# A change to a kernel

A Trainium2 kernel in Tile. Each change is traced through the code before it is run; then its result is given, and at the end why.

## The inputs

From the reference program:

~~~python
D_MODEL = 1024
BATCH = 1
SEQ = 512
DEPTH = 2
DN_HEADS = 8
DN_HEAD_DIM = 128
DN_WIDTH = DN_HEADS * DN_HEAD_DIM
DN_CONV = 4
DN_CHUNK = 64
DA_HEADS = 12
DA_HEAD_DIM = 64
DA_WIDTH = DA_HEADS * DA_HEAD_DIM
DA_PATTERNS = ((128, 1), (512, 4), (2048, 16))
DA_BLOCK = 128
ALIBI_MAX_EXP = 8.0
D_FF = 2816
MACARON_WEIGHT = 0.5
NORM_EPS = 1e-6
N_ADA = 9
IN_SPLITS = (3 * DN_WIDTH, DN_WIDTH, DN_HEADS, DN_HEADS,
             DA_WIDTH, DA_WIDTH, DA_WIDTH, D_MODEL, D_MODEL)
IN_COLS = 3 * DN_WIDTH + DN_WIDTH + 2 * DN_HEADS + 3 * DA_WIDTH + 2 * D_MODEL
kernel_name = "hybrid_deltanet_dilated_attn_macaron_adaln"
_drawn_inputs = setup_inputs
def setup_inputs(seed: int = 0) -> dict:
    key = jax.random.key(seed)
    ks = jax.random.split(key, 24)
    f32 = jnp.float32
    D = D_MODEL
    def nrm(k, shape, scale):
        return jax.random.normal(k, shape, f32) * scale
    x = nrm(ks[0], (BATCH, SEQ, D), 1.0)
    c = nrm(ks[1], (BATCH, D), 1.0)
    ada_w = nrm(ks[2], (DEPTH, D, N_ADA * D), 0.5 * D ** -0.5)
    ada_b = nrm(ks[3], (DEPTH, N_ADA * D), 0.02)
    ln_ffn1 = 1.0 + nrm(ks[4], (DEPTH, D), 0.02)
    ln_mix = 1.0 + nrm(ks[5], (DEPTH, D), 0.02)
    ln_ffn2 = 1.0 + nrm(ks[6], (DEPTH, D), 0.02)
    ffn1_wg = nrm(ks[7], (DEPTH, D, D_FF), D ** -0.5)
    ffn1_wu = nrm(ks[8], (DEPTH, D, D_FF), D ** -0.5)
    ffn1_wd = nrm(ks[9], (DEPTH, D_FF, D), D_FF ** -0.5)
    w_in = nrm(ks[10], (DEPTH, D, IN_COLS), D ** -0.5)
    conv_w = nrm(ks[11], (DEPTH, DN_CONV, 3 * DN_WIDTH), DN_CONV ** -0.5)
    a_log = jnp.log(jax.random.uniform(ks[12], (DEPTH, DN_HEADS), f32, 1.0, 16.0))
    dt = jnp.exp(jax.random.uniform(ks[13], (DEPTH, DN_HEADS), f32,
                                    math.log(1e-3), math.log(1e-1)))
    dt_bias = dt + jnp.log(-jnp.expm1(-dt))
    dn_norm = 1.0 + nrm(ks[14], (DEPTH, DN_HEAD_DIM), 0.02)
    w_a = nrm(ks[15], (DEPTH, DN_WIDTH, D), DN_WIDTH ** -0.5)
    w_b = nrm(ks[16], (DEPTH, DA_WIDTH, D), DA_WIDTH ** -0.5)
    w_o = nrm(ks[17], (DEPTH, D, D), D ** -0.5)
    ffn2_wg = nrm(ks[18], (DEPTH, D, D_FF), D ** -0.5)
    ffn2_wu = nrm(ks[19], (DEPTH, D, D_FF), D ** -0.5)
    ffn2_wd = nrm(ks[20], (DEPTH, D_FF, D), D_FF ** -0.5)
    final_norm = 1.0 + nrm(ks[21], (D,), 0.02)
    return {"x": x, "c": c, "ada_w": ada_w, "ada_b": ada_b,
            "ln_ffn1": ln_ffn1, "ln_mix": ln_mix, "ln_ffn2": ln_ffn2,
            "ffn1_wg": ffn1_wg, "ffn1_wu": ffn1_wu, "ffn1_wd": ffn1_wd,
            "w_in": w_in, "conv_w": conv_w, "a_log": a_log, "dt_bias": dt_bias,
            "dn_norm": dn_norm, "w_a": w_a, "w_b": w_b, "w_o": w_o,
            "ffn2_wg": ffn2_wg, "ffn2_wu": ffn2_wu, "ffn2_wd": ffn2_wd,
            "final_norm": final_norm}
def setup_inputs(seed=0):
    import zlib
    import numpy as np
    out = dict(_drawn_inputs(seed))
    spreads = {}
    factors = {'ln_ffn1': 8.0, 'ln_mix': 8.0, 'ln_ffn2': 8.0, 'dn_norm': 8.0, 'final_norm': 2.75}
    for name, (base, spread) in spreads.items():
        noise = np.random.default_rng([zlib.crc32(name.encode()), seed]).standard_normal(out[name].shape)
        drawn = base * np.exp(spread * noise) if base else spread * noise
        out[name] = __import__('jax').numpy.asarray(drawn.astype(out[name].dtype))
    for name, factor in factors.items():
        out[name] = (out[name] * factor).astype(out[name].dtype)
    return out
~~~

## The kernel

This version passes the check below. Parts that the changes do not touch are left out, as marked.

~~~python
import math
from contextlib import ExitStack
import concourse.bass as bass
import concourse.tile as tile
from concourse import mybir
from concourse._compat import with_exitstack
F32 = mybir.dt.float32
F32R = mybir.dt.float32r
I32 = mybir.dt.int32
AF = mybir.ActivationFunctionType
OP = mybir.AluOpType
AX = mybir.AxisListType
PSUM = bass.MemoryType.PSUM
DRAM = bass.MemoryType.DRAM
L = 2
D = 1024
S = 512
NF = 8
FF = 22
NT = 4
DH = 8
EPS = 1e-6
JOIN = (2, 1, 1, 1, 1, 1, 1, 0)
TAIL = 4
LAT, MARGIN = 150, 200
SUMS, SPREAD = 24, 54
NBIG = 84
AHEAD = 1.75
CHUNKS = ((0, 6), (6, 12), (12, 16), (16, 22))
T_BA = -1
T_DA = 32
T_GA = 50
T_GB = 58
MIX = ([("head", i) for i in range(4)] + [("pair", 0), ("pair", 1), ("head", 4), ("pair", 2), ("head", 5),
                                          ("pair", 3), ("head", 6), ("pair", 4), ("head", 7), ("pair", 5)])
def ffn_order(first):
    seq = [("gu", i) for i in range(first)]
    nxt = first
    for ci, (lo, hi) in enumerate(CHUNKS):
        while nxt < min(hi + 1, FF):
            seq.append(("pair", nxt))
            nxt += 2
        seq.append(("down", ci))
    return seq
def first_gu(l, f):
    return 6 if (l, f) == (0, 0) else 4
@with_exitstack
def trunk(ctx: ExitStack, tc: tile.TileContext, x, c, ada_w, ada_b, ln, w_gu, w_dn, w_in, w_ba, conv_w,
# ... lines 49 to 51 left out
    const = ctx.enter_context(tc.tile_pool(name="const", bufs=1))
    wp = ctx.enter_context(tc.tile_pool(name="wp", bufs=1))
    bigp = ctx.enter_context(tc.tile_pool(name="bigp", bufs=NBIG))
    dnp = ctx.enter_context(tc.tile_pool(name="dnp", bufs=1))
    sp = ctx.enter_context(tc.tile_pool(name="sp", bufs=2))
    psp = ctx.enter_context(tc.tile_pool(name="psp", bufs=8, space=PSUM))
    drp = ctx.enter_context(tc.tile_pool(name="drp", bufs=2, space=DRAM))
    uid = [0]
    def nm(s):
        uid[0] += 1
        return f"{s}_{uid[0]}"
    def big(s, shape=(128, 512), dt=F32):
        return bigp.tile(list(shape), dt, name=nm(s), tag="big")
    def bank(s, shape=(128, 512)):
        return psp.tile(list(shape), F32, name=nm(s), tag="ps")
    def small(s, shape, dt=F32, bufs=2):
        return sp.tile(list(shape), dt, name=nm(s), tag=s, bufs=bufs)
    clock, ready = {"S": 0.0, "D": 0.0}, {}
    est = {"mark": 0.0}
    PRICE = {"V": (66, 1.042), "A": (93, 0.83), "P": (150, 2.1)}
    class Engine:
        def __init__(self, key, engine):
            self.key, self.engine = key, engine
            clock[key] = 0.0
# ... lines 76 to 99 left out
    V, A, P, T = (Engine(k_, e_) for k_, e_ in zip("VAPT", (nc.vector, nc.scalar, nc.gpsimd, nc.tensor)))
    def load(out, in_):
        clock["S"] = max(clock["S"], clock["T"], ready.get(in_.tensor.name, 0.0) + LAT) + 475
        clock["D"] = max(clock["D"], clock["S"] + 650) + 4 * math.prod(out.shape) / 360
        ready[out.tensor.name] = clock["D"] + 500
        est["mark"] = max(est["mark"], clock["D"] + 500)
        nc.sync.dma_start(out=out, in_=in_)
    cm = const.tile([128, 4, 128], F32, name="cm")
    triu, after, ident, onesm = (cm[:, i, :] for i in range(4))
    caT = [None, None]
    h = [big("h") for k in range(NF)]
    sel = const.tile([128, 16], F32, name="sel")
    after_r = const.tile([128, 128], F32R, name="after_r")
    lnt = const.tile([128, 3 * L, NF], F32, name="lnt")
    fin = const.tile([128, NF], F32, name="fin")
    adab = const.tile([128, L, 72], F32, name="adab")
    mod = const.tile([128, L, 72], F32, name="mod")
    acc2 = const.tile([128, L, 72, 2], F32, name="acc2")
    cw = const.tile([128, L, 24, 4], F32, name="cw")
    dnn = const.tile([128, L], F32, name="dnn")
    alog = const.tile([128, L, DH], F32, name="alog")
    dtb = const.tile([128, L, DH], F32, name="dtb")
# ... lines 122 to 124 left out
    def c_load():
        for i in range(2):
            caT[i] = big("ca")
            nc.sync.dma_start(out=caT[i], in_=bass.AP(tensor=c.tensor, offset=c.offset + 512 * i,
                                                      ap=[[0, 128], [1, 512]]))
    def c_silu():
        for i in range(2):
            t = big("ct")
            A.activation(out=t, in_=caT[i], func=AF.Tanh, scale=0.5)
            V.scalar_tensor_tensor(out=caT[i], in0=t, scalar=1.0, in1=caT[i], op0=OP.add, op1=OP.mult)
# ... lines 135 to 156 left out
    def run(lane, gen):
        lanes[lane].append([gen, 0.0])
    def tick():
        for n in lanes:
            step(n)
        ada_tick()
    def drain(*names):
        while any(lanes[n] for n in names):
            t = clock["T"]
            for n in lanes:
                step(n)
            if clock["T"] == t:
                clock["T"] += 100
# ... lines 170 to 208 left out
    st = {"load": 0, "split": 0, "use": 0, "ahead": 3, "lead": 0, "raw": 4}
    raws, splits, sums, pend = {}, {}, {}, []
    ADD_AGE = 3
    def w_load():
# ... lines 213 to 218 left out
        if narrow:
            raws[n] = wp.tile([128, nk, 32], F32, name=nm("wb"), tag="wb", bufs=1)
# ... lines 221 to 239 left out
    def w_add(age=0):
        while pend and pend[0][0] >= age:
            _, out, src = pend.pop(0)
            nc.gpsimd.dma_start(out=out, in_=src, accum_op=OP.add)
        for p in pend:
            p[0] += 1
    def weight(job):
        return 4 if job[1] is None else 1
    def halves(r):
        wh, wl = big("wh", (128, r.shape[1], 128), F32R), big("wl", (128, r.shape[1], 128), F32R)
        A.activation(out=wh, in_=r, func=AF.Copy)
        V.tensor_tensor(out=wl, in0=r, in1=wh.bitcast(F32), op=OP.subtract)
        return wh, wl
    def w_sums(n):
        while st["load"] <= n + 1:
            w_load()
        w_add()
        (a11, a12), (s1, a22) = (raws[i] for i in (n, n + 1))
        s2, s4 = (big(f"ws{i}", (128, 4, 128)) for i in (2, 4))
        P.tensor_tensor(out=s2, in0=s1, in1=a11, op=OP.add)
        P.tensor_tensor(out=s4, in0=a12, in1=s2, op=OP.add)
        sums[n] = [s1, s2, *sums[n], s4]
# ... lines 262 to 268 left out
        for n_, j_ in jobs[st["split"]:st["split"] + 4]:
# ... lines 270 to 292 left out
    def w_fill():
        while len(raws) < st["raw"] and st["load"] < len(units):
            w_load()
    def w_ahead(lead):
        while st["split"] < len(jobs) and st["lead"] < lead:
            w_split()
    def w_get(key, ahead=None, part=None):
        job = jobs[st["use"]]
        ahead = st["ahead"] if ahead is None else ahead
        assert units[job[0]][0] == key and job[1] == part, (units[job[0]][0], key, job, part)
        while st["split"] <= st["use"]:
            if ahead < 0:
                break
            w_split()
        st["use"] += 1
        st["lead"] -= weight(job)
        w_ahead(4 * ahead)
        return splits.pop(job)
    Q = 3
    def mm_list(lst, q=Q):
        for i, (ps, lhsT, rhs, start, stop) in enumerate(lst):
            T.matmul(ps, lhsT=lhsT, rhs=rhs, start=start, stop=stop, skip_group_check=q != Q)
            if i % q == q - 1:
                tick()
    def passes(w, xs, ks, sl=slice(0, S)):
        return ([(w[k][0], xs[k][0][:, sl]) for k in ks] + [(w[k][1], xs[k][0][:, sl]) for k in ks]
                + [(w[k][0], xs[k][1][:, sl]) for k in ks])
    def dense(key, xs):
        w = w_get(key)
        ps = bank("mm")
        lst = passes(w, xs, range(len(xs)))
        mm_list([(ps, a, b, i == 0, i == len(lst) - 1) for i, (a, b) in enumerate(lst)])
        return ps
    def dense_pair(keys, us, ts):
        X, Y, Z = bank("mX"), bank("mY"), bank("mZ")
# ... lines 328 to 330 left out
        def b(k0, sl):
            return [(us[k][0][:, sl], us[k][1][:, sl]) for k in range(k0, k0 + 4)]
        def copy(out, ps):
            A.activation(out=out, in_=ps[:, lo], func=AF.Copy)
        def add(out, ps):
            V.tensor_tensor(out=out, in0=ps[:, lo], in1=out, op=OP.add)
        def copy_add(out, ps):
            copy(c3, ps)
            V.tensor_tensor(out=out, in0=c3, in1=out, op=OP.add)
# ... lines 340 to 349 left out
        return c1, c2
    def dense_late(keys, xs):
        ws = [w_get(k_) for k_ in keys]
        pss = [bank("mm") for _ in keys]
        n = len(xs) - 1
        for w, ps in zip(ws, pss):
            lst = passes(w, xs, range(n))
            mm_list([(ps, a, b, i == 0, False) for i, (a, b) in enumerate(lst)])
        for w, ps in zip(ws, pss):
            lst = passes(w, xs, [n])
            mm_list([(ps, a, b, False, i == 2) for i, (a, b) in enumerate(lst)])
        return pss
# ... lines 362 to 374 left out
    NADA = 4
    def ada_load():
        n = ada["load"]
        if n < len(ada_seq):
            l, col, i = ada_seq[n]
            r = big("ad")
            load(out=r, in_=ada_w[l, col][:, 512 * i:512 * i + 512])
            ada_raw[n] = r
            ada["load"] += 1
    def ada_step(split=False):
        n = ada["pos"]
        while ada["load"] < min(n + (NADA if ada["rate"] > 0 else 1), ada["stop"]):
# ... lines 387 to 397 left out
    def ada_tick():
        if ada["rate"] <= 0 or ada["pos"] >= ada["stop"]:
            return
        ada["cnt"] += ada["rate"]
        while ada["cnt"] >= 1 and ada["pos"] < ada["stop"]:
            ada["cnt"] -= 1
            ada_step()
    def ada_need(l, g):
        sl = slice(8 * g, 8 * g + 8)
        last = max(i for i, (l_, c_, _) in enumerate(ada_seq) if l_ == l and sl.start <= c_ < sl.stop)
        while ada["pos"] <= last:
            ada_step()
        m = mod[:, l, sl]
        V.tensor_tensor(out=m, in0=acc2[:, l, sl, 0], in1=acc2[:, l, sl, 1], op=OP.add)
        V.tensor_tensor(out=m, in0=m, in1=adab[:, l, sl], op=OP.add)
        return m
# ... lines 414 to 424 left out
        for _ in range(iters):
# ... lines 426 to 437 left out
    def rsqrt_small(E, v, n, s):
        for y in rsqrt_ops(E, v, n, s):
            pass
        return y
    nacc = {}
    HALF = [slice(0, 256), slice(256, 512)]
    def norm_sq(k, sl=slice(0, S)):
        if k == 0:
            nacc["t"] = big("acc")
        sq = nacc["t"] if k == 0 else big("sq")
        A.activation(out=sq[:, sl], in_=h[k][:, sl], func=AF.Square)
        def add():
            if k:
                V.tensor_tensor(out=nacc["t"][:, sl], in0=nacc["t"][:, sl], in1=sq[:, sl], op=OP.add)
        return add
    def norm_acc(k, adds):
        adds.append(norm_sq(k))
        if len(adds) > 1:
            adds.pop(0)()
    class Norm:
        def __init__(self, t0, n):
            self.t0, self.n, self.acc = t0, n, nacc["t"]
        def sums(self):
            self.ps = bank("ns")
            self.b = self.ps[:, :128 * self.n] if self.n < NT else bank("nb")
            c0 = 128 * self.n if self.n < NT else 0
            for i in range(self.n):
                t = self.t0 + i
                T.matmul(self.ps[:, c0 + i:c0 + i + 1], lhsT=self.acc[:, 128 * t:128 * t + 128],
                         rhs=onesm[:, 0:1], start=True, stop=True)
            self.src = self.ps[:, c0:c0 + self.n]
        def newton(self):
            v = small("nv", [128, self.n])
            V.tensor_scalar(out=v, in0=self.src, scalar1=1.0 / D, scalar2=EPS, op0=OP.mult, op1=OP.add)
            yield
            it = rsqrt_ops(V, v, self.n, "nr")
            for y in it:
                self.r = y
                yield
        def spread(self):
            for i in range(self.n):
                T.matmul(self.b[:, 128 * i:128 * i + 128], lhsT=self.r[:, i:i + 1].to_broadcast([128, 128]),
                         rhs=ident, start=True, stop=True)
    def gains(l, i):
        sh, sc = ada_need(l, 3 * i), ada_need(l, 3 * i + 1)
        G = small("G", [128, NF], bufs=4)
        V.scalar_tensor_tensor(out=G, in0=sc, scalar=1.0, in1=lnt[:, 3 * l + i, :], op0=OP.add, op1=OP.mult)
        return G, sh
    def u_ops(k, u, sl, b, G, sh, y=None):
        n = sl.stop - sl.start
        y1, y = big("y1"), big("y")[:, :n] if y is None else y[:, sl]
        V.tensor_tensor(out=y1[:, :n], in0=h[k][:, sl], in1=b, op=OP.mult)
        A.activation(out=u[0][:, sl], in_=y1[:, :n], func=AF.Identity, scale=G, bias=sh)
        P.tensor_scalar(out=y, in0=y1[:, :n], scalar1=G, scalar2=sh, op0=OP.mult, op1=OP.add)
        def low():
            V.tensor_tensor(out=u[1][:, sl], in0=y, in1=u[0][:, sl].bitcast(F32), op=OP.subtract)
        return y, low
    def halves_sums(ys):
        lo, hi = HALF
        h12 = dnp.tile([128, 4, 2, 256], F32R, name=nm("th"), tag="MT")
        l12 = dnp.tile([128, 4, 2, 256], F32R, name=nm("tl"), tag="W")
        h34 = [dnp.tile([128, 2, 2, 256], F32R, name=nm("th"), tag=t_) for t_ in ("bt", "R")]
        ts = [[None] * 4 for _ in range(4)]
        l34 = [None] * 4
        def make(k0):
            for k in range(k0, 4, 2):
# ... lines 504 to 507 left out
                E = (P, V)[k0]
# ... lines 509 to 524 left out
    def pull(gen, n=1):
        for _ in range(n):
            next(gen, None)
    def tail(keys, xs, gt, nxt, Gs, adds):
        o0 = NF - len(keys)
        ws = [w_get(k_, ahead=len(keys) - 1 - i) for i, k_ in enumerate(keys)]
# ... lines 531 to 533 left out
        def mms(j, hf):
            lst = passes(ws[j], xs, range(nk), HALF[hf])
            return [(pss[j][:, HALF[hf]], a, b, i == 0, i == len(lst) - 1) for i, (a, b) in enumerate(lst)]
        def upd(j, hf):
            o, sl = o0 + j, HALF[hf]
            V.scalar_tensor_tensor(out=h[o][:, sl], in0=pss[j][:, sl], scalar=gt[:, o:o + 1], in1=h[o][:, sl],
                                   op0=OP.mult, op1=OP.add)
            return norm_sq(o, sl)
# ... lines 542 to 551 left out
        def to(pos):
            nonlocal at
            mm_list(rest[at:pos])
            at = pos
# ... lines 556 to 566 left out
        def scaled(E, k, hf):
            z = zs[4 * hf + k // 2][:, k % 2, :]
            if E is A:
                A.activation(out=z, in_=h[k][:, HALF[hf]], func=AF.Copy, scale=fin[:, k:k + 1])
            else:
                E.tensor_scalar(out=z, in0=h[k][:, HALF[hf]], scalar1=fin[:, k:k + 1], scalar2=None, op0=OP.mult)
        def result(k, b, hf):
            z = zs[4 * hf + k // 2]
            V.tensor_tensor(out=z, in0=z, in1=b[:, None, :].to_broadcast([128, 2, 256]), op=OP.mult)
            nc.sync.dma_start(out=out[k:k + 2, :, HALF[hf]].rearrange("k p s -> p k s"), in_=z)
# ... lines 577 to 604 left out
        us = [(big("uh", dt=F32R), big("ul", dt=F32R)) for _ in range(NF)]
        narrow = [k_[0] == "in" and k_[2] == T_BA for k_ in nxt[2]]
        ys = {}
        yt = [big("y") for _ in range(NF)] if not any(narrow) else [None] * NF
        def first(k, hf):
            for w, p, thin in zip(nws, pn, narrow):
                if thin:
                    for j in range(k - 3, k + 1) if k % 4 == 3 else ():
                        c = slice(32 * (j % 4), 32 * (j % 4) + 32)
                        T.matmul(p[c, HALF[hf]], lhsT=w[:, j, :], rhs=ys.pop(j),
                                 start=j < 4, stop=j >= 4)
                else:
                    for part in range(2):
                        T.matmul(p[:, HALF[hf]], lhsT=w[k][part], rhs=us[k][0][:, HALF[hf]],
                                 start=k == 0 and part == 0, stop=False)
        def late(hf):
            return [(p[:, HALF[hf]], w[k][0], us[k][1][:, HALF[hf]], False, k == NF - 1)
                    for w, p, thin in zip(nws, pn, narrow) if not thin for k in range(NF)]
        def uo(k, hf):
            ys[k], low = u_ops(k, us[k], HALF[hf], (n0, n1)[hf].b, G[:, k:k + 1], sh[:, k:k + 1], yt[k])
            return low
        g1 = n1.newton()
        low = None
        for k in range(NF):
            nlow = uo(k, 0)
            if k == 1:
                adds.append(upd(TAIL - 1, 1))
                adds.pop(0)()
            if k == 2:
                adds.pop(0)()
            if k >= 4:
                pull(g1)
# ... lines 637 to 663 left out
    def start(l, keys):
# ... lines 665 to 667 left out
        def loads(k):
            if k < NF:
                ada_load()
                ada_load()
                for _ in range(JOIN[k]):
                    w_load()
                ada_load()
                ada_load()
# ... lines 676 to 693 left out
        def y1():
            if len(y1s) < NF:
                t = big("y1")
                V.tensor_tensor(out=t, in0=h[len(y1s)], in1=nm_.b, op=OP.mult)
                y1s.append(t)
        def mm(j, q, part, x):
            T.matmul(pss[j], lhsT=ws[j][q][part], rhs=us[q][x], start=q == part == x == 0,
                     stop=q == NF - 1 and x == 1)
        def joining(k):
            for _ in range(JOIN[k]):
                w_split(load=False)
                ws.append(w_get(keys[len(ws)], ahead=-1))
        def scales(k):
            for _ in range(2):
                ada_step(split=True)
        scales(0)
        for k in range(NF):
# ... lines 711 to 750 left out
            for j in range(now):
                mm(j, k, 0, 1)
        A.activation(out=after_r, in_=after, func=AF.Copy)
        V.tensor_tensor(out=sel, in0=ident[:, 0:16], in1=ident[:, 32:48], op=OP.add)
        for g in (64, 96):
# ... lines 756 to 759 left out
    def split(y, s):
        hi, lo = big(s + "h", dt=F32R), big(s + "l", dt=F32R)
        A.activation(out=hi, in_=y, func=AF.Copy)
        V.tensor_tensor(out=lo, in0=y, in1=hi.bitcast(F32), op=OP.subtract)
        return hi, lo
    def ffn(l, f, us, pss, ts, nxt):
        act = {}
        st.update(ahead=AHEAD, raw=4)
        ada.update(rate=0.13, stop=min(len(ada_seq), 144 * l + 96 * f + 80))
        if (l, f) != (0, 0):
            ada["rate"] = 0.0
            c_load()
            def late():
                for _ in range(24):
                    yield False
                c_silu()
                ada["rate"] = 0.13
            run("post", late())
        seq = ffn_order(first_gu(l, f))
        def gate(cs, done):
            for c_, sign in zip(cs, (0.5, -0.5)):
                t = big("t")
                A.activation(out=t, in_=c_, func=AF.Tanh, scale=sign)
                yield
                V.scalar_tensor_tensor(out=c_, in0=t, scalar=1.0, in1=c_, op0=OP.add, op1=OP.mult)
                done.append(c_)
                yield
        def product(i, gs, done, ups):
            for j, (c_, y) in enumerate(zip(gs, ups)):
                while len(done) <= j:
                    yield False
                V.tensor_tensor(out=y, in0=c_, in1=y, op=OP.mult)
                yield
                act[i + j] = split(y, "a")
                yield
# ... lines 795 to 797 left out
        for (pg, _), t in zip(there, tanhs):
            A.activation(out=t, in_=pg, func=AF.Tanh, scale=0.5)
        for (pg, pu), t, y in zip(there, tanhs, ys):
            V.scalar_tensor_tensor(out=t, in0=t, scalar=1.0, in1=pg, op0=OP.add, op1=OP.mult)
            V.tensor_tensor(out=y, in0=t, in1=pu, op=OP.mult)
        for i, y in enumerate(ys):
            act[i] = split(y, "a")
        for kind, i in seq[len(there):]:
# ... lines 806 to 822 left out
            else:
# ... lines 824 to 828 left out
                lo, hi = CHUNKS[i]
                xs = [act.pop(j) for j in range(lo, hi)]
                last = i == len(CHUNKS) - 1
                st["ahead"] = 4 if last else AHEAD
                if last:
                    ada["rate"] = 0.0
# ... lines 835 to 837 left out
                while o < (NF - TAIL if last else NF):
                    if last and o:
                        st["ahead"] = 3 + o
                    if last and o == 0:
                        pd = dense_late([("dn", l, f, i, q) for q in range(3)], xs)
                    else:
                        pd = [dense(("dn", l, f, i, o), xs)]
                    for p in pd:
                        V.scalar_tensor_tensor(out=h[o], in0=p, scalar=gt[:, o:o + 1], in1=h[o],
# ... lines 847 to 849 left out
                        o += 1
        return tail([("dn", l, f, i, q) for q in range(NF - TAIL, NF)], xs, gt, nxt, Gs, adds)
    def mixer(l, us, pss, _, nxt):
        hd = {}
        sc = {}
        def g_chain(pba):
            ba = big("ba")
            A.activation(out=ba, in_=pba, func=AF.Copy)
            yield
            pt = bank("bat", [128, NT, 16])
            for t in range(NT):
                T.matmul(pt[:, t, :], lhsT=ba[:, 128 * t:128 * t + 128], rhs=sel, start=True, stop=True)
            yield
            eb = small("eb", [128, NT, DH])
            A.activation(out=eb, in_=pt[:, :, :DH], func=AF.Exp, scale=-1.0)
            xa = small("xa", [128, NT, DH])
            V.tensor_tensor(out=xa, in0=pt[:, :, DH:], in1=dtb[:, l:l + 1, :].to_broadcast([128, NT, DH]),
                            op=OP.add)
            na = small("na", [128, NT, DH])
            V.scalar_tensor_tensor(out=na, in0=xa, scalar=-1.0, in1=xa, op0=OP.mult, op1=OP.min)
            V.tensor_scalar(out=xa, in0=xa, scalar1=0.0, scalar2=None, op0=OP.max)
            ea = small("ea", [128, DH])
            A.activation(out=ea, in_=alog[:, l, :], func=AF.Exp)
            en = small("en", [128, NT, DH])
            A.activation(out=en, in_=na, func=AF.Exp)
            P.tensor_scalar(out=eb, in0=eb, scalar1=1.0, scalar2=None, op0=OP.add)
            P.tensor_scalar(out=ea, in0=ea, scalar1=-1.0, scalar2=None, op0=OP.mult)
            yield
            beta = small("beta", [128, NT, DH])
            V.reciprocal(out=beta, in_=eb)
            dn_ = small("dn_", [128, NT, DH])
            P.tensor_scalar(out=dn_, in0=en, scalar1=2.0, scalar2=None, op0=OP.add)
            yield
            V.reciprocal(out=dn_, in_=dn_)
            P.tensor_tensor(out=en, in0=en, in1=dn_, op=OP.mult)
            P.tensor_tensor(out=dn_, in0=en, in1=en, op=OP.mult)
            p = small("pl", [128, NT, DH])
            P.tensor_scalar(out=p, in0=dn_, scalar1=2.0 / 15, scalar2=2.0 / 13, op0=OP.mult, op1=OP.add)
            for n in (11, 9, 7, 5, 3, 1):
                P.tensor_tensor(out=p, in0=p, in1=dn_, op=OP.mult)
                P.tensor_scalar(out=p, in0=p, scalar1=2.0 / n, scalar2=None, op0=OP.add)
            P.tensor_tensor(out=p, in0=p, in1=en, op=OP.mult)
            P.tensor_tensor(out=p, in0=p, in1=xa, op=OP.add)
            g = small("g", [128, NT, DH])
            P.tensor_tensor(out=g, in0=p, in1=ea[:, None, :].to_broadcast([128, NT, DH]), op=OP.mult)
            yield
            pg = bank("gs", [128, 3, NT, DH])
            for i, m in enumerate((triu, after, onesm)):
                T.matmul(pg[:, i], lhsT=m, rhs=g, start=True, stop=True)
            yield
            ex = small("ex", [128, 3, NT, DH])
            A.activation(out=ex, in_=pg, func=AF.Exp)
            neg = small("neg", [128, NT, DH])
            V.tensor_scalar(out=neg, in0=ex[:, 0], scalar1=-1.0, scalar2=None, op0=OP.mult)
            gh, gl = small("gh", [128, NT, DH], F32R), small("gl", [128, NT, DH], F32R)
            A.activation(out=gh, in_=g, func=AF.Copy)
            P.tensor_tensor(out=gl, in0=g, in1=gh.bitcast(F32), op=OP.subtract)
            sc.update(beta=beta, g=(gh, gl), eg=ex[:, 0], ed=ex[:, 1], el=ex[:, 2], neg=neg)
        def qkv(kind, hh, ps):
            base = {"q": 0, "k": 8, "v": 16}[kind]
            w = cw[:, l, base + hh, :]
            y = big("cy")
            A.activation(out=y, in_=ps, func=AF.Copy, scale=w[:, 3:4])
            yield
            for j in range(1, 4):
# ... lines 915 to 928 left out
        def head_prep(hh, MT, i, ds_m):
            while ("v", hh) not in hd or "neg" not in sc or (hh >= 4 and "inv" not in hd):
                yield False
            kT, qT, vT, sqq = hd["k", hh], hd["q", hh], hd["v", hh], hd.pop(("sqq", hh))
            pk = bank("pk", [128, NT, 128])
            for t in range(NT):
# ... lines 935 to 941 left out
            A.activation(out=sqk, in_=pk, func=AF.Square)
            kt = big("kt", (128, NT, 128))
            A.activation(out=kt, in_=pk, func=AF.Copy)
            ss = small("ss", [128, 2 * NT])
            V.tensor_reduce(out=ss[:, :NT], in_=sqk, axis=AX.X, op=OP.add)
# ... lines 947 to 952 left out
            pd = bank("pd", [128, NT, 128])
            for i_, g in enumerate(gu):
                T.matmul(pd, lhsT=after_r, rhs=g, start=i_ == 0, stop=i_ == 1)
            P.tensor_scalar(out=ss, in0=ss, scalar1=4 * EPS, scalar2=None, op0=OP.add)
# ... lines 957 to 969 left out
            E = big("E", (128, NT, 128))
# ... lines 971 to 979 left out
            hd["vt", hh] = vt
            P.tensor_tensor(out=kt, in0=kt, in1=ced.unsqueeze(2).to_broadcast([128, NT, 128]), op=OP.mult)
            hd["kt", hh] = kt
            yield
            pm = bank("pm", [128, NT, 128])
# ... lines 985 to 1001 left out
        def inverse(MT, W, ds_m, second):
            while second and "scan" not in hd:
                yield False
            bt = dnp.tile([64, 32, 32], F32, name=nm("bt"), tag="bt")
            R = dnp.tile([64, 32, 32], F32, name=nm("R"), tag="R")
# ... lines 1007 to 1012 left out
            for j in range(31):
                n, m = 31 - j, j + 1
                tmp = dnp.tile([64, 256], F32, name=nm("tmp"), tag="tmp")
# ... lines 1016 to 1020 left out
            RT = dnp.tile([64, 32, 32], F32, name=nm("RT"), tag="bt")
# ... lines 1022 to 1024 left out
            for src in (R, RT):
                ds_ = drp.tile([4, 16, 32, 32], F32, name=nm("ds"), tag="ds2")
# ... lines 1027 to 1029 left out
            X = dnp.tile([128, 16, 64], F32, name=nm("X"), tag="R")
            P.memset(X, 0.0)
            yield
            for ds_, dst, wide in zip(dss, (X, W), (False, True)):
                for b in range(4):
                    c0 = 32 * b if wide else 32 * (b % 2)
# ... lines 1036 to 1044 left out
            Y = big("Y", (128, 16, 32))
            A.activation(out=Y[32:64], in_=py[32:64], func=AF.Copy)
            V.tensor_copy(out=Y[96:128], in_=py[96:128])
            yield
# ... lines 1049 to 1059 left out
            for s in (0, 64):
                A.activation(out=X[s + 32:s + 64, :, 0:32], in_=p1[s + 32:s + 64], func=AF.Copy, scale=-1.0)
                V.tensor_scalar(out=W[s:s + 32, :, s + 32:s + 64], in0=p2[s:s + 32], scalar1=-1.0,
                                scalar2=None, op0=OP.mult)
            yield
            Ys = []
            for q in range(2):
# ... lines 1067 to 1073 left out
                Y = big("Y2", (128, 8, 64))
                (A.activation(out=Y[64:128], in_=py[64:128], func=AF.Copy) if q == 0 else
                 V.tensor_copy(out=Y[64:128], in_=py[64:128]))
                Ys.append(Y)
            yield
            for q in range(2):
# ... lines 1080 to 1083 left out
                yield
                (A.activation(out=W[0:64, 8 * q:8 * q + 8, 64:128], in_=pw[0:64], func=AF.Copy, scale=-1.0)
                 if q == 0 else
                 V.tensor_scalar(out=W[0:64, 8 * q:8 * q + 8, 64:128], in0=pw[0:64], scalar1=-1.0,
                                 scalar2=None, op0=OP.mult))
            yield
        def scan(heads, W):
            st_ = None
            n = len(heads)
            for t in range(NT):
                tt = slice(128 * t, 128 * t + 128)
                if t:
                    p1 = bank("p1", [128, 4, 128])
                    for i, hh in enumerate(heads):
                        T.matmul(p1[:, i, :], lhsT=hd["k", hh][:, tt], rhs=st_[:, i, :], start=True, stop=True)
                    yield
                    R = big("R", (128, 4, 128))
                    for i, hh in enumerate(heads):
                        V.scalar_tensor_tensor(out=R[:, i, :], in0=p1[:, i, :], scalar=sc["neg"][:, t, hh:hh + 1],
                                               in1=hd["vt", hh][:, t, :], op0=OP.mult, op1=OP.add)
                    po = bank("po", [128, 4, 128])
                    for i, hh in enumerate(heads):
                        T.matmul(po[:, i, :], lhsT=hd["q", hh][:, tt], rhs=st_[:, i, :], start=True, stop=True)
                    yield
                pw = bank("pw", [128, 4, 128])
                for i, hh in enumerate(heads):
                    T.matmul(pw[:, i, :], lhsT=W[:, 4 * i + t, :],
                             rhs=R[:, i, :] if t else hd["vt", hh][:, t, :], start=True, stop=True)
                if t:
                    o = big("o", (128, 4, 128))
                    for i, hh in enumerate(heads):
                        A.activation(out=o[:, i, :], in_=po[:, i, :], func=AF.Copy,
                                     scale=sc["eg"][:, t, hh:hh + 1])
                yield
                w = big("w", (128, 4, 128))
                A.activation(out=w, in_=pw, func=AF.Copy)
                yield
                if t < NT - 1:
                    pst = bank("pst", [128, 4, 128])
                    for i, hh in enumerate(heads):
                        T.matmul(pst[:, i, :], lhsT=hd["kt", hh][:, t, :], rhs=w[:, i, :], start=True, stop=True)
                    yield
                    new = big("st", (128, 4, 128))
                    if t == 0:
                        A.activation(out=new, in_=pst, func=AF.Copy)
                    else:
                        for i, hh in enumerate(heads):
                            V.scalar_tensor_tensor(out=new[:, i, :], in0=st_[:, i, :],
                                                   scalar=sc["el"][:, t, hh:hh + 1], in1=pst[:, i, :],
                                                   op0=OP.mult, op1=OP.add)
                    st_ = new
                po2 = bank("po2", [128, 4, 128])
                for i, hh in enumerate(heads):
                    T.matmul(po2[:, i, :], lhsT=hd["qk", hh][:, t, :], rhs=w[:, i, :], start=True, stop=True)
                yield
                if t:
                    V.tensor_tensor(out=o, in0=o, in1=po2, op=OP.add)
                else:
                    o = big("o", (128, 4, 128))
                    A.activation(out=o, in_=po2, func=AF.Copy)
                hd["o", heads[0], t] = o
                sq = big("osq", (128, 4, 128))
# ... lines 1146 to 1153 left out
            rq = small("rqs", [128, 4, NT])
            for i, hh in enumerate(heads):
                P.tensor_copy(out=rq[:, i, :], in_=hd["rq", hh])
            ss = hd["ss", h0]
# ... lines 1158 to 1165 left out
            for t in range(NT):
                o = hd["o", h0, t]
                V.tensor_tensor(out=o, in0=o, in1=ro[:, :, t:t + 1].to_broadcast([128, 4, 128]), op=OP.mult)
                if h0 == 0:
                    yield
                    od = drp.tile([128, 4, 128], F32, name=nm("od"), tag="od", bufs=4)
# ... lines 1172 to 1174 left out
        def post(heads):
            if heads[0] == 0:
# ... lines 1177 to 1179 left out
                    hd["o", 0, t] = o
                yield
            for i, hh in enumerate(heads):
                pt = bank("pt", [128, NT, 128])
                for t in range(NT):
                    T.transpose(pt[:, t, :], hd["o", heads[0], t][:, i, :], ident)
                yield
                y = big("oy")
                V.scalar_tensor_tensor(out=y, in0=pt.rearrange("p a b -> p (a b)"), scalar=dnh[:, :],
                                       in1=hd["z", hh], op0=OP.mult, op1=OP.mult)
                hd["oa", hh] = split(y, "oa")
                yield
        def heads2(ps, kd):
            mine, other = (slice(0, 64), slice(64, 128)), (slice(64, 128), slice(0, 64))
            hi = [big(kd + "c", dt=F32R) for a in range(2)]
            for a in range(2):
                A.activation(out=hi[a][mine[a]], in_=ps[mine[a]], func=AF.Copy)
            if kd == "aq":
                rest = big(kd + "r", dt=F32R)
                for a in range(2):
                    V.tensor_tensor(out=rest[mine[a]], in0=ps[mine[a]], in1=hi[a][mine[a]].bitcast(F32),
                                    op=OP.subtract)
                for a in range(2):
                    load(out=hi[a][other[a]].bitcast(F32), in_=rest[mine[a]].bitcast(F32))
                return hi, None
            lo = [big(kd + "l", dt=F32R) for a in range(2)]
            for a in range(2):
                V.tensor_tensor(out=lo[a][mine[a]], in0=ps[mine[a]], in1=hi[a][mine[a]].bitcast(F32),
                                op=OP.subtract)
            for x in (hi, lo):
                for a in range(2):
                    load(out=x[a][other[a]].bitcast(F32), in_=x[a][mine[a]].bitcast(F32))
            return hi, lo
        def attn():
            def bias(p):
                if "al" not in pr.setdefault(p, {}):
                    pr[p]["al"] = [big("al") for a in range(2)]
                    for a in range(2):
                        load(out=pr[p]["al"][a], in_=alibi[2 * p + a])
            items = [(p, qt, a) for p in range(6) for qt in range(NT) for a in range(2)]
            N = len(items)
            pr, it = {}, {}
            for i in range(N + 5):
                if 4 <= i < N + 4:
                    x = it[i - 4]
                    x["PT"] = big("PT", (128, NT, 128))
                    n_ = items[i - 4][1] + 1
                    A.activation(out=x["PT"][:, :n_, :], in_=x["pT"][:, :n_, :], func=AF.Copy)
                if 1 <= i < N + 1:
                    p, qt, a = items[i - 1]
                    x, n = it[i - 1], (qt + 1) * 128
                    ps, sn, mx = x["s"], big("sn"), small("mx", [128, 1])
                    V.tensor_tensor_reduce(out=sn[:, :n], in0=ps[:, :n], in1=pr[p]["al"][a][:, 512 - n:],
                                           op0=OP.add, op1=OP.min, scale=-0.125, scalar=3.0e38, accum_out=mx)
                    ls, rl = small("ls", [128, 1]), small("rl", [128, 1])
                    A.activation(out=sn[:, :n], in_=sn[:, :n], func=AF.Exp, scale=-1.0, bias=mx, accum_out=ls)
                    V.reciprocal(out=rl, in_=ls)
                    V.tensor_scalar(out=sn[:, :n], in0=sn[:, :n], scalar1=rl, scalar2=None, op0=OP.mult)
                    x["sn"] = sn
                yield [it[i - 3]["sn"]] if 3 <= i < N + 3 else False
                if 3 <= i < N + 3:
                    p, qt, a = items[i - 3]
                    x = it[i - 3]
                    x["pT"] = bank("aT", [128, NT, 128])
                    for kt in range(qt + 1):
                        T.transpose(x["pT"][:, kt, :], x["sn"][:, kt * 128:kt * 128 + 128], ident)
                both = 5 <= i < N + 5 and items[i - 5][2] == 1
                yield [it[i - 5]["PT"]] if both else False
                if both:
                    p, qt, _ = items[i - 5]
                    xs, r = (it.pop(i - 6), it.pop(i - 5)), pr[p]
                    if qt == 0:
                        r["ob"] = bank("ob")
                    for kt in range(qt + 1):
                        for a, x in enumerate(xs):
                            T.matmul(r["ob"][64 * a:64 * a + 64, qt * 128:qt * 128 + 128],
                                     lhsT=r["v"][:, kt, 64 * a:64 * a + 64], rhs=x["PT"][:, kt, :],
                                     start=kt == 0, stop=kt == qt)
                    if qt == NT - 1:
                        if p < 5:
                            o_ = big("ob")
                            A.activation(out=o_, in_=r["ob"], func=AF.Copy)
                        else:
                            o_ = split(r["ob"], "ob")
                        hd["ob", p] = o_
                if i < N:
                    p, qt, a = items[i]
                    if (qt, a) == (NT - 1, 0) and p < 5:
                        bias(p + 1)
                    if (qt, a) == (0, 0):
                        while ("av", p) not in hd:
                            yield False
                        yield [hd["av", p], *hd["aq", p][0], *hd["ak", p][0], *hd["ak", p][1]]
                        r = pr.setdefault(p, {})
                        bias(p)
                        pv = bank("pav", [128, NT, 128])
                        for t in range(NT):
                            T.transpose(pv[:, t, :], hd["av", p][:, 128 * t:128 * t + 128], ident)
                        r["v"] = big("avt", (128, NT, 128))
                        A.activation(out=r["v"], in_=pv, func=AF.Copy)
                    n = (qt + 1) * 128
                    ps = bank("as")
                    qs = slice(qt * 128, n)
                    for j in range(2):
                        T.matmul(ps[:, :n], lhsT=hd["aq", p][0][a][:, qs], rhs=hd["ak", p][j][a][:, :n],
                                 start=j == 0, stop=j == 1)
                    it[i] = {"s": ps}
                yield [it[j][n_] for j, n_ in ((i, "s"), (i - 3, "pT")) if 0 <= j < N]
        st.update(ahead=2, raw=3)
        dnh = small("dnh", [128, 1])
        V.tensor_scalar(out=dnh, in0=dnn[:, l:l + 1], scalar1=0.5, scalar2=None, op0=OP.mult)
        run("dn0", g_chain(pss.pop(0)))
        hs = drp.tile([NF, 128, S], F32, name=nm("hs"), tag="hs")
        for k in range(NF):
            nc.gpsimd.dma_start(out=hs[k], in_=h[k])
        grp = {}
        for kind, i in MIX:
            if kind == "head":
                if i % 4 == 0:
                    grp = dict(MT=dnp.tile([128, 16, 128], F32, name=nm("MT"), tag="MT"),
                               W=dnp.tile([128, 16, 128], F32, name=nm("W"), tag="W"),
                               ds=drp.tile([4, 16, 32, 32], F32, name=nm("dsm"), tag="dsm"))
                for kd, base in (("k", 8), ("q", 0), ("v", 16)):
                    ps = pss.pop(0) if pss else dense(("in", l, base + i), us)
                    run("post", qkv(kd, i, ps))
                lane = f"dn{i // 4}"
                run(lane, head_prep(i, grp["MT"], i % 4, grp["ds"]))
                if i % 4 == 3:
                    run(lane, inverse(grp["MT"], grp["W"], grp["ds"], i > 4))
                    run(lane, scan(list(range(i - 3, i + 1)), grp["W"]))
            else:
                for b, kd in enumerate(("aq", "ak", "av")):
                    ps = dense(("in", l, T_DA + 6 * b + i), us)
                    if kd == "av":
                        hd[kd, i] = big(kd)
                        A.activation(out=hd[kd, i], in_=ps, func=AF.Copy)
                    else:
                        hd[kd, i] = heads2(ps, kd)
                if i == 0:
                    run("at", attn())
        sg = []
        for o in range(8):
            if o == 7:
                obs = [split(hd["ob", p], "ob") for p in range(4)]
            ps = dense(("in", l, T_GB + o), us)
            t = big("sg")
            A.activation(out=t, in_=ps, func=AF.Tanh, scale=0.5)
            sg.append(t)
        drain("at")
        obs += [split(hd["ob", 4], "ob"), hd["ob", 5]]
        c_load()
        c_silu()
        ada.update(rate=0.18, stop=144 * l + 128)
        for o in range(8):
            ps = dense(("b", l, o), obs)
# ... lines 1335 to 1365 left out
        o = 0
        st["ahead"] = 4
        while o < NF - TAIL:
            if o:
                st["ahead"] = 3 + o
            pd = (dense_late([("o", l, q) for q in range(3)], ms) if o == 0 else [dense(("o", l, o), ms)])
            for p in pd:
# ... lines 1373 to 1383 left out
def kernel(x, c, ada_w, ada_b, ln_ffn1, ln_mix, ln_ffn2, ffn1_wg, ffn1_wu, ffn1_wd, w_in, conv_w,
# ... lines 1385 to 1389 left out
    ins = {k: np.asarray(v) for k, v in dict(
        x=x, c=c, ada_w=ada_w, ada_b=ada_b, wg1=ffn1_wg, wu1=ffn1_wu, wd1=ffn1_wd, wg2=ffn2_wg,
        wu2=ffn2_wu, wd2=ffn2_wd, w_in=w_in, w_a=w_a, w_b=w_b, w_o=w_o).items()}
    def cols(w):
        l_, k_, m_ = w.shape
        return np.ascontiguousarray(
            w.reshape(l_, k_ // 128, 128, m_ // 128, 128).transpose(0, 3, 2, 1, 4)).reshape(
                l_, m_ // 128, 128, k_)
    def per_part(v):
        v = np.asarray(v)
        v = v.reshape(v.shape[:-1] + (v.shape[-1] // 128, 128))
        return np.ascontiguousarray(np.moveaxis(v, -1, 0))
# ... lines 1402 to 1408 left out
    for f in range(2):
        for i, nme in enumerate("gu"):
            gu[:, f, :, i] = cols(ins[f"w{nme}{f + 1}"])
    arrays["w_gu"] = gu
# ... lines 1413 to 1422 left out
    arrays["dn_norm"] = np.ascontiguousarray(np.asarray(dn_norm).T)
    for n_ in ("w_a", "w_b", "w_o"):
        arrays[n_] = cols(ins[n_])
    arrays["final_norm"] = per_part(final_norm)
    i_ = np.arange(128)[:, None]
# ... lines 1428 to 1434 left out
    arrays["cmask"] = np.ascontiguousarray(np.stack(
        [j_[:, None] <= j_[None, :], j_[:, None] > j_[None, :], np.eye(128), np.ones((128, 128))],
        axis=1).astype(f32))
    nc = _bacc.Bacc("TRN2", target_bir_lowering=False, num_devices=1)
    feed, args = {}, []
    for name, a in arrays.items():
        a = np.ascontiguousarray(a)
        feed[f"in_{name}_dram"] = a
        args.append(nc.dram_tensor(f"in_{name}_dram", a.shape, mybir.dt.from_np(a.dtype), kind="ExternalInput").ap())
    args.append(nc.dram_tensor("out_0_dram", (NF, 128, S), F32, kind="ExternalOutput").ap())
# ... lines 1445 to 1453 left out
~~~

## The check

Each version is built for the chip and then run in the instruction-level simulator with its race detector on. The run must end, and the outputs must be finite and agree with the reference within bounds. A version can fail by a data race, a semaphore race, a deadlock, NaN or inf, wrong values, a read of memory that it has not written, or a refusal by the build. The simulator fills memory that was never written with NaN and refuses most reads of bytes that still belong to an earlier tile. Tile gives a tile its slot at its first write; tiles of one tag take their slots in the order in which the code first writes them, while other ready work may be reordered; a deadlock over slots is found when the kernel is built.

## Change 1, to the kernel above

~~~diff
--- before.py
+++ after.py
@@ -1222,9 +1222,13 @@
             for i in range(N + 5):
                 if 4 <= i < N + 4:
                     x = it[i - 4]
-                    x["PT"] = big("PT", (128, NT, 128))
-                    n_ = items[i - 4][1] + 1
-                    A.activation(out=x["PT"][:, :n_, :], in_=x["pT"][:, :n_, :], func=AF.Copy)
+                    p, qt, a = items[i - 4]
+                    if qt % 2 == 0:
+                        pr[p]["PT", a] = [big("PT", (128, 2, 256)) for _ in range(qt // 2 + 1)]
+                    for j, t in enumerate(pr[p]["PT", a]):
+                        n_ = min(2, qt + 1 - 2 * j)
+                        A.activation(out=t[:, :n_, 128 * (qt % 2):128 * (qt % 2) + 128],
+                                     in_=x["pT"][:, 2 * j:2 * j + n_, :], func=AF.Copy)
                 if 1 <= i < N + 1:
                     p, qt, a = items[i - 1]
                     x, n = it[i - 1], (qt + 1) * 128
@@ -1243,17 +1247,19 @@
                     x["pT"] = bank("aT", [128, NT, 128])
                     for kt in range(qt + 1):
                         T.transpose(x["pT"][:, kt, :], x["sn"][:, kt * 128:kt * 128 + 128], ident)
-                both = 5 <= i < N + 5 and items[i - 5][2] == 1
-                yield [it[i - 5]["PT"]] if both else False
+                both = 5 <= i < N + 5 and items[i - 5][1] % 2 == 1 and items[i - 5][2] == 1
+                yield pr[items[i - 5][0]]["PT", 1] if both else False
                 if both:
                     p, qt, _ = items[i - 5]
-                    xs, r = (it.pop(i - 6), it.pop(i - 5)), pr[p]
-                    if qt == 0:
+                    r = pr[p]
+                    if qt == 1:
                         r["ob"] = bank("ob")
                     for kt in range(qt + 1):
-                        for a, x in enumerate(xs):
-                            T.matmul(r["ob"][64 * a:64 * a + 64, qt * 128:qt * 128 + 128],
-                                     lhsT=r["v"][:, kt, 64 * a:64 * a + 64], rhs=x["PT"][:, kt, :],
+                        q0 = 128 * (kt == qt)
+                        for a in range(2):
+                            T.matmul(r["ob"][64 * a:64 * a + 64, qt * 128 - 128 + q0:qt * 128 + 128],
+                                     lhsT=r["v"][:, kt, 64 * a:64 * a + 64],
+                                     rhs=r["PT", a][kt // 2][:, kt % 2, q0:],
                                      start=kt == 0, stop=kt == qt)
                     if qt == NT - 1:
                         if p < 5:
@@ -1285,7 +1291,7 @@
                                  start=j == 0, stop=j == 1)
                     it[i] = {"s": ps}
                 yield [it[j][n_] for j, n_ in ((i, "s"), (i - 3, "pT")) if 0 <= j < N]
-        st.update(ahead=2, raw=3)
+        st.update(ahead=2, raw=2)
         dnh = small("dnh", [128, 1])
         V.tensor_scalar(out=dnh, in0=dnn[:, l:l + 1], scalar1=0.5, scalar2=None, op0=OP.mult)
         run("dn0", g_chain(pss.pop(0)))
~~~

### Trace

1. Hunks in order.
 - Hunk 1a, in `attn`'s copy stage: the per-item tile `x["PT"]` of (128, NT, 128) becomes a list `pr[p]["PT", a]` of `big` tiles (128, 2, 256), made when `qt % 2 == 0`. Tag "big", 84 slots, 2 KiB per partition each, as before.
 - Hunk 1b: the copies write `t[:, :n_, 128 * (qt % 2):...]` from `x["pT"][:, 2 * j:2 * j + n_, :]`, PSUM to SBUF on ScalarE.
 - Hunk 2: the product with v runs only for odd `qt`, at `a == 1`, with 256 query columns (128 on the diagonal block). It reads `r["PT", a]`, the `ob` bank is made at `qt == 1`, and the `it.pop` calls are gone.
 - Hunk 3: `st.update(ahead=2, raw=3)` becomes `raw=2`.

2. Shapes of the copies.
 - qt=0: a list of 1 tile, j=0, n_=min(2,1)=1. Key block 0, columns 0:128 are written.
 - qt=1: same list, n_=2. Blocks 0 and 1, columns 128:256.
 - qt=2: a new list of 2 tiles; j=0 n_=2, j=1 n_=min(2,1)=1; columns 0:128.
 - qt=3: same list, n_=2 twice, columns 128:256.
 Source blocks 2j to 2j+n_-1 never exceed qt, and `for kt in range(qt + 1): T.transpose(...)` wrote them for the same item one trip earlier. Source and destination both have n_ × 128 elements. A ScalarE read of PSUM with a write to SBUF is legal. `range(qt // 2 + 1)` agrees with the number of blocks.

3. Names. `pr` and `it` are set before the loop. `pr[p]` is made by `r = pr.setdefault(p, {})` in the trip where item (p,0,0) enters, four trips before its copy. `p, qt, a` are reassigned from `items[...]` in every later block that uses them, so the new assignment does not leak. `t` is reassigned by `for t in range(NT)` before its other use. No unbound name remains.

4. Would the right lists, if they were the ones read, hold everything needed? For qt=1, kt=0 reads tile 0 block 0 columns 0:256, written by qt=0 and qt=1; kt=1 reads block 1 columns 128:256, written by qt=1. For qt=3, kt=2 reads tile 1 block 0 in full and kt=3 reads block 1 columns 128:256, all written by qt=2 and qt=3. The never-written corner (block 1, columns 0:128 in the diagonal tile) is skipped by `q0 = 128 * (kt == qt)`. So the layout is sound, provided the list is still the same one when it is read.

5. Is it? The list is keyed by (p, a) only and lives in `pr[p]`, where the old tile lived in its own item's dict. The copy stage handles item i-4 and the product handles item i-5, and the copy stage stands first in the loop body. The items for p=0 are: 0=(qt 0,a 0), 1=(0,1), 2=(1,0), 3=(1,1), 4=(2,0), 5=(2,1), 6=(3,0), 7=(3,1).
 - i=4: item 0 makes list A0 under ("PT",0).
 - i=5: item 1 makes list A1 under ("PT",1). The product looks at item 0, qt even, and is skipped.
 - i=6: item 2 adds columns 128:256 to A0.
 - i=7: item 3 adds columns 128:256 to A1. The product looks at item 2, where a=0, and is skipped.
 - i=8: the copy stage takes item 4 with qt=2, so `if qt % 2 == 0` holds and `pr[p]["PT", a] = [...]` replaces A0 by a fresh list B0 of two tiles. Only columns 0:128 of B0 are written here. Later in the same trip, `both` holds for item 3 (qt=1, a=1).

6. The product at i=8, qt=1. For kt=0, a=0: `rhs=r["PT", a][kt // 2][:, kt % 2, q0:]` is B0[0][:, 0, 0:256]. Columns 0:128 hold the qt=2 weights, where qt=0 weights were due; columns 128:256 have no writer yet. For kt=1, a=0: B0[0][:, 1, 128:256], unwritten in full. The writer of those columns is item 6 (qt=3, a=0), copied at i=10, two trips later in code order. For a=1 the list is still A1, because item 5 is copied only at i=9.

7. Can the generator's yields change this order? The assignment and the read sit in one generator body with two yields between them. A yield only pauses the body; it cannot move the replacement at the top of trip 8 after the product of trip 8. Scheduling cannot help either: the read names the tile B0[0], and a read written before the later write is ordered ahead of it. This fault is therefore met on every schedule, at the first product of pair 0.

8. Last trips of a pair: item 7 (3,1) is consumed at i=12, while the copy stage takes item 8, which belongs to p=1, and `pr[1]` is another dict. The qt=3 product is safe; only qt=1 is hit, in every pair.

9. What lies in B0[0] columns 128:256? The tile comes from tag "big", 84 slots shared by h, weights, ffn activations and others. The tile owns its slot from the first write, in columns 0:128, but the rest carries an earlier tile's bytes, or the NaN fill if the slot was never used. By the mixer the ring has turned over many times, so earlier bytes are the likely content, and the simulator refuses that read. Either content is a read of bytes this tile never wrote.

10. PSUM side of the product. Start at kt=0 covers 256 columns, kt=1 only the upper 128 with stop. The Trainium skill's PSUM page says a matmul without `first_mm` adds where the column's bit is set, so the narrower last matmul adds on its 128 columns and the lower 128 are already complete. The two a halves use partitions 0-63 and 64-127, different quadrants, so their bits do not clash. At qt=3 the start clears bits of the first half's finished columns, not their data. Whether a group check minds the narrower stop is not printed.

11. Removal of `it.pop`: the dict keeps Python references; Tile's release depends on a tile's accessors, so slots are not held by it. `raw=2` limits `w_fill` to fewer raw units; `w_sums` loads what it needs itself through `while st["load"] <= n + 1: w_load()`. The bodies of `w_load` and `w_split` are partly left out; nothing printed needs a third raw unit.

12. Weighing. The certain fault is the replacement of ("PT",0) one trip before its last reader, which sends TensorE to columns never written in the new tile. It precedes any output comparison, so wrong values would only be seen if the read were let through. The NaN fill, should the slot be fresh, is the less likely content. The forecast is a refused read of unwritten or stale bytes.

Verdict before the run: it reads memory that it has not written, or goes out of bounds (chance of passing: 3 in 100).

### Result

The version read memory that it had not written, or went out of bounds.

~~~text
RuntimeError: Attempt to read data for sbuf tensor PT_1382_6114 (id: 1244) accessed memory that's potentially conflicting with
  - wl_1284_5799 (line 64, id: 1170)
~~~

## Trying a fix

Steps 5 and 6 found this fault. `PT_1382_6114` (id 1244) is the replacement list's tile, read by the first product; its unwritten columns still carry bytes of `wl_1284_5799` (id 1170), `wl` from `halves`; line 64 is likely `big`'s. The repair keeps both lists addressable: `qt // 2` joins the key.

~~~diff
--- before.py
+++ after.py
@@ -1225,6 +1225,6 @@
                     p, qt, a = items[i - 4]
                     if qt % 2 == 0:
-                        pr[p]["PT", a] = [big("PT", (128, 2, 256)) for _ in range(qt // 2 + 1)]
-                    for j, t in enumerate(pr[p]["PT", a]):
+                        pr[p]["PT", qt // 2, a] = [big("PT", (128, 2, 256)) for _ in range(qt // 2 + 1)]
+                    for j, t in enumerate(pr[p]["PT", qt // 2, a]):
                         n_ = min(2, qt + 1 - 2 * j)
                         A.activation(out=t[:, :n_, 128 * (qt % 2):128 * (qt % 2) + 128],
@@ -1249,5 +1249,5 @@
                         T.transpose(x["pT"][:, kt, :], x["sn"][:, kt * 128:kt * 128 + 128], ident)
                 both = 5 <= i < N + 5 and items[i - 5][1] % 2 == 1 and items[i - 5][2] == 1
-                yield pr[items[i - 5][0]]["PT", 1] if both else False
+                yield pr[items[i - 5][0]]["PT", items[i - 5][1] // 2, 1] if both else False
                 if both:
                     p, qt, _ = items[i - 5]
@@ -1260,5 +1260,5 @@
                             T.matmul(r["ob"][64 * a:64 * a + 64, qt * 128 - 128 + q0:qt * 128 + 128],
                                      lhsT=r["v"][:, kt, 64 * a:64 * a + 64],
-                                     rhs=r["PT", a][kt // 2][:, kt % 2, q0:],
+                                     rhs=r["PT", qt // 2, a][kt // 2][:, kt % 2, q0:],
                                      start=kt == 0, stop=kt == qt)
                     if qt == NT - 1:
~~~

The qt=1 product now reads the lists written by qt 0 and 1, the qt=3 product those of 2 and 3, and every column read has a writer. The old lists live on beside the new ones: at most five PT tiles of the 84 "big" slots, against three before the change, so a slot deadlock is possible but unlikely with raw=2. The narrower stop on the diagonal block could still trouble a group check. Passing is likelier than not. Chance of passing: 77 in 100.

The patched version passed the check.

The pass confirms that each product now finds its own list, and that neither the slots nor the narrower stop at `stop=kt == qt` fails the check; it was not run on a chip. The patch cures the fault and adds no ordering beyond the reads and writes of the right tiles. It gives up no part of the change. No run tested `raw=2` alone.

## Why change 1 failed

A tile reached through a key shared between trips must stay under that key until its last reader has looked it up. The copy stage works on item i-4 and stands ahead of the product, which works on item i-5, so the next group's producer runs first. Before the change, `x["PT"]` lived in its own item's dict `it[i - 4]` and no later item could replace it.

On a chip (not run) the first matmul would take qt=2 weights and leftover bytes, so the attention output would be wrong; the code settles that.

The trace in hindsight. Steps 5 and 6 decided it: the replacement at the top of trip i=8, ahead of the product for item 3 later in that trip. Step 9's expectation of an earlier tile's bytes rather than NaN is confirmed by the message. Step 12 is false on one point: it puts the replacement one trip before its last reader, where step 5 and the code have both in trip i=8. Step 3 is inexact: for p of 1 and above, `bias(p + 1)` has already made `pr[p]` through `pr.setdefault(p, {})` two trips before item (p,0,0) enters; its conclusion stands. Step 10's open doubt, whether a group check minds a narrower stop, is settled by the patched version, which keeps that start and stop. Step 11 on `raw=2` rested partly on left-out lines of `w_load` and `w_split`; the patched version keeps `raw=2` and passes.

To carry over. When a per-item buffer in a software-pipelined loop is moved to a shared key, run the trip in which the next group's producer stands ahead of the previous group's last reader, and check that the key tells the two groups apart, or that the reader has looked up its tile before the replacement.
